# A change to a kernel

A Trainium2 kernel in raw Bass. Each change is traced through the code before it is run; then its result is given, and at the end why.

## The inputs

From the reference program:

~~~python
D_MODEL = 1024
BATCH = 1
SEQ = 1024
DEPTH = 1
GRID_W = 64
CTX_LEN = 256
MIX_DIM = D_MODEL
ATT_DIM = MIX_DIM // 2
CONV_DIM = MIX_DIM - ATT_DIM
HEAD_DIM = 64
N_HEADS = ATT_DIM // HEAD_DIM
NA_ROWS = 8
NA_COLS = 16
CONV_WIDTH = 31
D_FF = 4 * D_MODEL
IN_PROJ_DIM = 3 * ATT_DIM + 2 * CONV_DIM
N_MOD = 6
ROPE_BASE = 10000.0
EPS = 1e-6
MEM_LEN = 256
N_HEADS_MLA = 8
QK_NOPE_DIM = 64
QK_ROPE_DIM = 32
QK_HEAD_DIM = QK_NOPE_DIM + QK_ROPE_DIM
V_HEAD_DIM = 64
Q_LORA_RANK = 3 * D_MODEL // 8
KV_LORA_RANK = D_MODEL // 4
MLA_WIDTH = N_HEADS_MLA * V_HEAD_DIM
CONV_WIDTH_2 = D_MODEL // 2
CONV_K = 3
N_HEADS_MEM = 4
MEM_HEAD_DIM = 128
MEM_WIDTH = N_HEADS_MEM * MEM_HEAD_DIM
N_BRANCH = 3
Q_BLOCK = 128
IN_SIZES = (Q_LORA_RANK, KV_LORA_RANK, QK_ROPE_DIM,
            CONV_WIDTH_2, CONV_WIDTH_2, CONV_WIDTH_2,
            MEM_WIDTH,
            MLA_WIDTH, CONV_WIDTH_2, MEM_WIDTH,
            N_BRANCH * D_MODEL)
IN_WIDTH = sum(IN_SIZES)
def setup_inputs(seed=0):
    out = dict(first_inputs(seed))
    for name, value in second_inputs(seed + 1).items():
        if name != "x":
            out[name + "_2"] = value
    return out
def setup_inputs(seed=0):
    import zlib
    import numpy as np
    out = dict(_drawn_inputs(seed))
    spreads = {}
    factors = {'ctx': 2.682,
     'norm1_g': 8.0,
     'norm2_g': 5.147,
     'dw_bias': 8.0,
     'conv_ln_g': 8.0,
     'conv_ln_b': 8.0,
     'rpb': 6.693,
     'b_gate_2': 4.6,
     'q_norm_g_2': 8.0,
     'kv_norm_g_2': 7.921,
     'q_head_g_2': 8.0,
     'k_head_g_2': 8.0,
     'mem_norm_g_2': 8.0,
     'mem_q_g_2': 8.0,
     'mem_k_g_2': 8.0,
     'conv_b_2': 6.959}
    for name, (base, spread) in spreads.items():
        noise = np.random.default_rng([zlib.crc32(name.encode()), seed]).standard_normal(out[name].shape)
        drawn = base * np.exp(spread * noise) if base else spread * noise
        out[name] = __import__('jax').numpy.asarray(drawn.astype(out[name].dtype))
    for name, factor in factors.items():
        out[name] = (out[name] * factor).astype(out[name].dtype)
    return out
~~~

## The kernel

This version passes the check below. Parts that the changes do not touch are left out, as marked.

~~~python
from contextlib import ExitStack
import numpy as np
import concourse.bass as bass
from concourse import mybir
F32 = mybir.dt.float32
F32R = mybir.dt.float32r
I32 = mybir.dt.int32
ALU = mybir.AluOpType
ACT = mybir.ActivationFunctionType
AX = mybir.AxisListType.X
P = 128
T = 1024
TT = T // P
HALF = 512
# ... lines 15 to 18 left out
W_GRID = 64
ROWS = T // W_GRID
HEADS = 8
HD = 64
NA_R, NA_C = 8, 16
TAPS = 31
# ... lines 25 to 28 left out
VARIANT = [0, 1, 2, 2, 2, 2, 3, 4]
# ... lines 30 to 36 left out
TABLE = 2 * W_GRID - 1
# ... lines 38 to 48 left out
STAGE_UNITS = [("q", 4), ("k", 4), ("v", 4), ("u", 8), ("out1", 8), ("mlp", 16 * FF_GROUPS), ("lat", 6),
               ("uq", 4), ("uk", 3), ("uv", 1), ("gattn", 4), ("br0", 12), ("cv", 16), ("br1", 12),
               ("mkq", 8), ("mv", 4), ("gmem", 4), ("br2", 12), ("out2", 8)]
N_UNITS = sum(n for _, n in STAGE_UNITS)
UNIT0 = {}
_at = 0
for _name, _n in STAGE_UNITS:
    UNIT0[_name] = _at
    _at += _n
ATTN_SPLIT = UNIT0["out1"] + 2
# ... lines 59 to 65 left out
SHARED = {tag: (kind, stages[:i]) for kind, stages in KINDS.items() for i, (tag, _) in enumerate(stages)}
COUNTS = {f"{tag}_{what}": 1 for tag, _ in KINDS["rms"] for what in ("root", "rs")} | {f"br{b}_part": 4 for b in range(3)}
def build(nc, x_t, ctx_t, mem_t, w_ada, w_ada_late, units, small, rope_c, rope_s, rpb_pad, mask, positions, out, x_spill,
# ... lines 69 to 73 left out
    def fixed(name, shape, offset, dt=F32):
        return nc.alloc_sbuf_tensor_at(name, [P, *shape], dt, offset=base + offset)
    def place(name, shape, kib, dt=F32):
        return nc.alloc_sbuf_tensor_at(name, [P, *shape], dt, offset=arena + int(kib * 1024))
    KIB = 1024
    w_raw = fixed("w_raw", [2, 1024], 0)
    w_hi = fixed("w_hi", [2, 1024], 8 * KIB, F32R)
    w_lo = fixed("w_lo", [2, 1024], 16 * KIB, F32R)
    tmp = fixed("tmp", [4, T], 24 * KIB)
    ident = fixed("ident", [P], 40 * KIB)
    ones = fixed("ones", [P], 40 * KIB + 512)
    par = fixed("par", [N_SMALL], 41 * KIB)
    der = fixed("der", [N_DERIVED], 41 * KIB + (4 * N_SMALL + 31) // 32 * 32)
    assert 4 * N_SMALL + 32 + 4 * N_DERIVED <= 2 * KIB
# ... lines 88 to 112 left out
    v_tok = place("v_tok", [TT, HALF], 80)
    glu = place("glu", [4, T + 2 * PAD], 40)
    conv = fixed("conv", [4, T], 24 * KIB)
# ... lines 116 to 118 left out
    o_tok = place("o_tok", [TT, HALF], 112)
# ... lines 120 to 130 left out
    q_h = place("q_h", [HEADS, T], 0)
    k_h = place("k_h", [HEADS, T], 64)
    v2 = place("v2", [TT, HALF], 128)
# ... lines 134 to 146 left out
    o_tok2 = place("o_tok2", [TT, HALF], 144)
# ... lines 148 to 157 left out
    o_mem = place("o_mem", [TT, HALF], 137)
# ... lines 159 to 162 left out
    prob = nc.alloc_sbuf_tensor_at("prob", [P, 2, T], F32, offset=base + 24 * KIB)
    prob_t = nc.alloc_sbuf_tensor_at("prob_t", [P, 2, TT, P], F32, offset=base + 32 * KIB)
    region = nc.alloc_psum_tensor("region", [P, 2, T], F32)
    aux = nc.alloc_psum_tensor("aux", [P, T], F32)
    pv = nc.alloc_psum_tensor("pv", [P, 2, HALF], F32)
    pv_flat = pv[:].rearrange("p a b -> p (a b)")
    sems = {}
    def sem(name):
        tag, _, what = name.partition("_")
        if tag in SHARED:
            name = f"{SHARED[tag][0]}_{what}"
        if name not in sems:
            sems[name] = nc.alloc_semaphore(name)
        return sems[name]
    def reach(e, name, value):
        tag, _, what = name.partition("_")
        if tag in SHARED:
            kind, before = SHARED[tag]
            value = value + sum(COUNTS.get(f"{t}_{what}", n) for t, n in before)
        e.wait_ge(sem(name), value)
# ... lines 183 to 185 left out
    class Pos:
        def __init__(self):
            self.use = 0
            self.count = {}
# ... lines 190 to 198 left out
    def copy(e, dst, src, **kw):
        return e.activation(dst, src, ACT.Copy, **kw)
    def mm3(pe, dst, wh, wl, xh, xl, first, last):
        pe.matmul(dst, wh, xh, start=first, stop=False)
        pe.matmul(dst, wh, xl, start=False, stop=False)
        return pe.matmul(dst, wl, xh, start=False, stop=last)
    def project(pe, use, unit, xh, xl, nk, width=T, m=P, off=0, step=P, wait_k=None):
# ... lines 206 to 208 left out
        for lo in range(0, width, HALF):
            n = min(HALF, width - lo)
            for k in range(nk):
                if wait_k is not None and lo == 0:
                    wait_k(k)
                w = slice(off + k * step, off + k * step + m)
                last = mm3(pe, region[0:m, r, lo:lo + n], w_hi[:, s, w], w_lo[:, s, w],
                           xh[:, k, lo:lo + n], xl[:, k, lo:lo + n], k == 0, k == nk - 1)
# ... lines 217 to 221 left out
    def project_pair(pe, arrive, xh, xl, wait_k, order=LAGGED):
        for n, k in order:
# ... lines 224 to 227 left out
            w = slice(k * P, k * P + P)
            for lo in (0, HALF):
                last = mm3(pe, region[:, n, lo:lo + HALF], w_hi[:, n, w], w_lo[:, n, w],
                           xh[:, k, lo:lo + HALF], xl[:, k, lo:lo + HALF], k == 0, k == KD - 1)
# ... lines 232 to 240 left out
    def project_tokens(pe, use, units, xh, xl, nk, tiles, cols, rhs):
        r = use % 2
        wait_region(pe, use)
        for i, t in enumerate(tiles):
            for k in range(nk):
                xs = slice(t * P, t * P + P)
# ... lines 247 to 253 left out
    def packed_sums(pe, dst, src, rows=P):
        for q in range(4):
            last = pe.matmul(dst[32 * q:32 * q + 32], ones[0:rows, 0:32], src[:, q * QTR:(q + 1) * QTR], start=True, stop=True)
        return last
    def spread(pe, dst, packed):
        for q in range(4):
            pick = ident[:, 32 * q:32 * q + 1].broadcast_to([P, P])
            last = pe.matmul(dst[:, q * QTR:(q + 1) * QTR], pick, packed, start=True, stop=True)
        return last
    def column_sums(pe, tag, src, nk, width, rows=P, ready=None):
        for k in range(nk):
            reach(pe, f"{tag}_sq", k + 1)
            for lo in range(0, width, HALF):
                n = min(HALF, width - lo)
                last = pe.matmul(aux[0:rows, lo:lo + n], ones[0:rows, 0:rows], src(k)[:, lo:lo + n],
                                 start=(k == 0), stop=(k == nk - 1))
            last.then_inc(sem(f"{tag}_sqmm"), 1)
    class Chain:
        def __init__(self, e, name):
            self.e, self.s, self.n = e, sem(name), 0
# ... lines 274 to 277 left out
    def meet(e, pos, engines=2):
        e.drain().then_inc(sem("stage_end"), 1)
        reach(e, "stage_end", 2 * pos.add("stages"))
        if engines == 3:
            reach(e, "tensor_stage_end", pos.add("tensor_stages"))
    def rms_act(e, ch, tag, src, nk, width, n, scale_from_ready=None, tmp=tmp, rs=3):
        for k in range(nk):
# ... lines 285 to 288 left out
            e.activation(tmp[:, k % 2, 0:width], src(k), ACT.Square).then_inc(sem(f"{tag}_sq"), 1)
        reach(e, f"{tag}_sqmm", nk)
        root_act(e, tag, tmp[:, rs, 0:width], aux[:, 0:width], n, eps_col)
    def root_act(e, tag, dst, src, n, eps):
        e.activation(dst, src, ACT.Sqrt, scale=1.0 / n, bias=eps).then_inc(sem(f"{tag}_root"), 1)
# ... lines 294 to 297 left out
    def rms_pe(e, tag, nk, width, tmp=tmp):
        column_sums(e, tag, lambda k: tmp[:, k % 2], nk, width)
    def rms_dve(e, ch, tag, width, tmp=tmp, rs=3):
        inverse_dve(e, tag, 1, tmp[:, rs, 0:width])
    def norm_act(e, ch, tag, nk, width, hi, scale, bias, func=ACT.Identity, tmp=tmp):
        for k in range(nk):
            t = tmp[:, k % 2, 0:width]
            reach(e, f"{tag}_nm", k + 1)
            e.activation(t, t, func, scale=scale(k), bias=bias(k) if bias else 0.0).then_inc(sem(f"{tag}_af"), 1)
            reach(e, f"{tag}_af", k + 1)
            copy(e, hi[:, k, 0:width], t).then_inc(sem(f"{tag}_hi"), 1)
    def norm_dve(e, ch, tag, nk, width, src, hi, lo, tmp=tmp, rs=None):
        def low(k):
            reach(e, f"{tag}_hi", k + 1)
            e.tensor_tensor(lo[:, k, 0:width], tmp[:, k % 2, 0:width], hi[:, k, 0:width].bitcast(F32),
                            ALU.subtract).then_inc(sem(f"{tag}_lo"), 1)
        for k in range(nk):
            if k >= 2:
                reach(e, f"{tag}_lo", k - 1)
            e.tensor_tensor(tmp[:, k % 2, 0:width], src(k), (tmp[:, 3] if rs is None else rs)[:, 0:width], ALU.mult)\
                .then_inc(sem(f"{tag}_nm"), 1)
            if k:
                low(k - 1)
        low(nk - 1)
        reach(e, f"{tag}_lo", nk)
    def split_act(e, tag, k, dst, src):
        copy(e, dst, src).then_inc(sem(f"{tag}_hi"), 1)
# ... lines 325 to 330 left out
    def ada_pe(e, pos):
        def turn(g):
            reach(e, "ada_row", g + 1)
            for j in range(4):
                m = 4 * g + j
                last = e.transpose(pv[:, 0, 2 * m:2 * m + 2], ada_row[0:2, g % 2, j * P:(j + 1) * P], ident[0:2, 0:2])
# ... lines 337 to 348 left out
    def ada_act(e, pos, ch):
        for g in range(N_ADA):
# ... lines 351 to 354 left out
            copy(e, ada_row[0:2, g % 2], region[0:2, use % 2, 0:HALF]).then_inc(free[use % 2], 1)
# ... lines 356 to 374 left out
    def late_turn(e):
        return e.transpose(pv[:, 1, 256:258], late_row[0:2], ident[0:2, 0:2])
# ... lines 377 to 394 left out
    def late_end_pe(e, pos):
        reach(e, "na_stored", HEADS * TT)
# ... lines 397 to 424 left out
    def proj1_act(e, pos, ch):
# ... lines 426 to 429 left out
        for j in range(4):
# ... lines 431 to 434 left out
            copy(e, tmp[:, 2 + j % 2], region[:, use % 2]).then_inc(free[use % 2], 1)
            use = pos.next_use()
            e.wait_ge(unit_done, UNIT0["k"] + j + 1)
            copy(e, k_ctx[:, j], region[:, use % 2, 0:CTX]).then_inc(free[use % 2], 1)
        for p in range(2):
            cols = slice(256 * p, 256 * p + 256)
            for g in range(2):
                use = pos.next_use()
                reach(e, "v_part", 2 * p + g + 1)
                copy(e, v_tok[:, 4 * g:4 * g + 4, cols],
# ... lines 445 to 447 left out
            copy(e, v_ctx[:, :, cols],
# ... lines 449 to 454 left out
    def proj1_dve(e, pos, ch):
        def rotate(dst, src, done=None):
            ch(e.stream_shuffle(tmp[:, 0], src, SWAP))
            ch(e.tensor_tensor(tmp[:, 0], tmp[:, 0], sin1[:], ALU.mult))
            ch(e.tensor_tensor(dst, src, cos1[:], ALU.mult))
            last = e.tensor_tensor(dst, dst, tmp[:, 0], ALU.add)
# ... lines 461 to 467 left out
            e.wait_ge(free[use % 2], use // 2 + 1)
            rotate(q_rot[:, j], q_t[:, j])
        for j in range(4):
            use = pos.next_use()
            pos.next_use()
            e.wait_ge(free[use % 2], use // 2 + 1)
            rotate(k_rot[:, j], tmp[:, 2 + j % 2], sem("k_rot"))
            reach(e, "k_rot", j + 1)
        last_v = 0
        for _ in range(6):
            last_v = pos.next_use()
        e.wait_ge(unit_done, UNIT0["u"] + 1)
        for j in range(4):
            ch(e.memset(glu[:, j, 0:PAD], 0.0))
            ch(e.memset(glu[:, j, PAD + T:], 0.0))
        for j in range(4):
            use = pos.next_use()
            e.wait_ge(free[use % 2], use // 2 + 1)
            use = pos.next_use()
            e.wait_ge(unit_done, UNIT0["u"] + 2 * j + 2)
            g = glu[:, j, PAD:PAD + T]
            e.tensor_tensor(g, region[:, use % 2], g, ALU.mult).then_inc(free[use % 2], 1)
            e.wait_ge(free[use % 2], use // 2 + 1)
            if j < 3:
# ... lines 492 to 498 stand in the diff
            self.split = min(self.nkt, 4)
            self.prob, self.prob_t = bufs
        def s(self, what):
            return sem(f"{self.tag}_{what}")
        def pe(self, e, pos):
            uses = {}
            def scores(i):
                use = uses[i] = pos.next_use()
                wait_region(e, use)
                self.score(e, i, region[:, use % 2]).then_inc(self.s("scored"), 1)
            def turn(i):
                reach(e, self.tag + "_prob", i + 1)
                if i:
                    reach(e, self.tag + "_pt_a", i)
                    if self.nkt > self.split:
                        reach(e, self.tag + "_pt_b", i)
                for b in range(self.nkt):
                    last = e.transpose(aux[:, b * P:(b + 1) * P], self.prob[:, i % 2, b * P:(b + 1) * P], ident[:])
                last.then_inc(self.s("turned"), 1)
            def values(i):
                reach(e, self.tag + "_pt_a", i + 1)
                if self.nkt > self.split:
                    reach(e, self.tag + "_pt_b", i + 1)
                if i >= 2:
                    reach(e, self.tag + "_stored", i - 1)
                if self.beside_pe:
                    self.beside_pe(e, i)
                for b in range(self.nkt):
                    last = e.matmul(pv[:, i % 2, 0:P], self.prob_t[:, i % 2, b], self.v_of(i, b),
                                    start=(b == 0), stop=(b == self.nkt - 1))
                last.then_inc(self.s("summed"), 1)
            for i in range(self.n + 3):
                if i < self.n:
                    scores(i)
                if 2 <= i < self.n + 2:
                    turn(i - 2)
                if i >= 3:
                    values(i - 3)
        def act(self, e, pos, ch):
            def exps(i):
                use = pos.next_use()
                src = self.prob[:, i % 2, 0:self.nkeys] if self.bias else region[:, use % 2, 0:self.nkeys]
                reach(e, self.tag + "_maxed", i + 1)
                if i >= 2:
                    reach(e, self.tag + "_turned", i - 1)
                if i >= 4:
                    reach(e, self.tag + "_stored", i - 3)
                e.activation(self.prob[:, i % 2, 0:self.nkeys], src, ACT.Exp, bias=neg_max[:, i % 4:i % 4 + 1],
                             accum_out=row_sum[:, i % 4:i % 4 + 1]).then_inc(self.s("prob"), 1)
                if not self.bias:
                    reach(e, self.tag + "_prob", i + 1)
                    e.sem_inc(free[use % 2], 1)
            def move(i):
                reach(e, self.tag + "_turned", i + 1)
                if i >= 2:
                    reach(e, self.tag + "_summed", i - 1)
# ... lines 555 to 560 stand in the diff
                    exps(i)
        def dve(self, e, pos, ch):
            def maxes(i):
                use = pos.next_use()
                reach(e, self.tag + "_scored", i + 1)
                if i >= 4:
                    reach(e, self.tag + "_prob", i - 3)
                if self.bias:
                    if i >= 2:
                        reach(e, self.tag + "_turned", i - 1)
                    reach(e, self.tag + "_bias", self.bias_count(i))
                    e.tensor_tensor_reduce(self.prob[:, i % 2, 0:self.nkeys], region[:, use % 2, 0:self.nkeys], self.bias(i),
                                           1.0, -3.0e38, ALU.add, ALU.max, row_max[:, i % 4:i % 4 + 1])\
                        .then_inc(free[use % 2], 1)
                    e.wait_ge(free[use % 2], use // 2 + 1)
                    e.tensor_scalar(neg_max[:, i % 4:i % 4 + 1], row_max[:, i % 4:i % 4 + 1], -1.0, None,
                                    ALU.mult).then_inc(self.s("maxed"), 1)
                else:
                    e.tensor_reduce(neg_max[:, i % 4:i % 4 + 1], region[:, use % 2, 0:self.nkeys], AX, ALU.max,
                                    negate=True).then_inc(self.s("maxed"), 1)
            def move(i):
                if self.nkt > self.split:
                    reach(e, self.tag + "_turned", i + 1)
                    if i >= 2:
                        reach(e, self.tag + "_summed", i - 1)
                    e.tensor_copy(self.prob_t[:, i % 2, self.split:self.nkt],
                                  aux[:, self.split * P:self.nkt * P].rearrange("p (b k) -> p b k", k=P))\
                        .then_inc(self.s("pt_b"), 1)
            def store(i):
                reach(e, self.tag + "_summed", i + 1)
                if self.beside_dve:
                    self.beside_dve(e, ch, i)
                ch(e.reciprocal(inv_sum[:, i % 4:i % 4 + 1], row_sum[:, i % 4:i % 4 + 1]))
                dst, cols = self.store(i)
# ... lines 595 to 600 stand in the diff
                    move(i - 2)
                if i >= 3:
                    store(i - 3)
                if self.extra:
                    self.extra(e, ch, i)
            reach(e, self.tag + "_stored", self.n)
    def first_key_row(t):
        return 2 * t + SHIFT[VARIANT[t]]
    def na_score(e, i, dst):
        h, t = divmod(i, TT)
        rows = slice(64 * (h % 2), 64 * (h % 2) + 64)
        j, qs, k0 = h // 2, slice(t * P, t * P + P), first_key_row(t) * W_GRID
        e.matmul(dst[:, 0:512], q_rot[rows, j, qs], k_rot[rows, j, k0:k0 + 512], start=True, stop=True)
        e.matmul(dst[:, 512:KEYS], q_rot[rows, j, qs], k_rot[rows, j, k0 + 512:k0 + KEYS], start=True, stop=True)
        return e.matmul(dst[:, KEYS:KEYS + CTX], q_t[rows, j, qs], k_ctx[rows, j], start=True, stop=True)
    def na_v(i, b):
        h, t = divmod(i, TT)
        cols = slice(P * (h // 2), P * (h // 2) + P)
        if b < KEYS // P:
            return v_tok[:, first_key_row(t) // 2 + b, cols]
        return v_ctx[:, b - KEYS // P, cols]
    def head_store(buf):
        def store(i):
            h, t = divmod(i, TT)
            return buf[:, t, h * 64:h * 64 + 64], slice(64 * (h % 2), 64 * (h % 2) + 64)
        return store
    def conv_tap(e, ch, n):
        j, k = divmod(n, TAPS)
        src, w = glu[:, j, k:k + T], sp_("dww", 1, j * TAPS + k)
        if k == 0:
            ch(e.tensor_scalar(conv[:, j], src, w, sp_("dwb", 1, j), ALU.mult, ALU.add))
        else:
            ch(e.scalar_tensor_tensor(out=conv[:, j], in0=src, scalar=w, in1=conv[:, j], op0=ALU.mult, op1=ALU.add))
    def conv_extra(e, ch, i):
        left = 4 * TAPS - 3 * EARLY_TAPS
        tiles = HEADS * TT - 2
        for n in range(left * i // tiles, min(left * (i + 1) // tiles, left)):
            conv_tap(e, ch, 3 * EARLY_TAPS + n)
    na = Attention("na", HEADS, KEYS + CTX, (na_prob, na_prob_t), na_score, na_v, head_store(o_tok),
                   bias=lambda i: bias_t[:, VARIANT[i % TT]], extra=conv_extra,
                   beside_pe=late_pe, beside_dve=late_dve)
    na.bias_count = lambda i: 5 * (i // TT) + VARIANT[i % TT] + 1
    def load_toep(e, h):
        for a in range(2):
            start = (h * 19 + 1 - a) * TABLE * W_GRID + W_GRID - 1
            src = bass.AP(rpb_pad.tensor, start, [[TABLE - 1, W_GRID], [TABLE * W_GRID, 18], [1, W_GRID]])
            e.dma_start(toep[h % 2][a * 64:a * 64 + 64], src).then_inc(sem(f"toep_ld{h % 2}"), 16)
# ... lines 648 to 668 left out
    def bias_pool(e):
        reach(e, "mask_ld1", 16)
        for h in range(HEADS):
            reach(e, f"toep_ld{h % 2}", 32 * (h // 2 + 1))
            for v in range(5):
                if h:
                    last_tile = max(t for t in range(TT) if VARIANT[t] == v)
                    reach(e, "na_maxed", TT * (h - 1) + last_tile + 1)
                if h or v:
                    bias_add(e, h, v)
            if h + 2 < HEADS:
                reach(e, "na_bias", 5 * (h + 1))
                load_toep(e, h + 2)
    def turn_back_pe(e, pos, tag, src):
        for j in range(4):
            use = pos.next_use()
            wait_region(e, use)
            for t in range(TT):
                last = e.transpose(region[:, use % 2, t * P:(t + 1) * P], src[:, t, j * P:(j + 1) * P], ident[:])
            last.then_inc(sem(f"{tag}_tb"), 1)
    def turn_back_act(e, pos, tag, hi):
        for j in range(4):
            use = pos.next_use()
            reach(e, f"{tag}_tb", j + 1)
            copy(e, hi[:, j], region[:, use % 2]).then_inc(sem(f"{tag}_tbhi"), 1)
    def turn_back_dve(e, pos, tag, hi, lo):
        for j in range(4):
            use = pos.next_use()
            reach(e, f"{tag}_tbhi", j + 1)
            e.tensor_tensor(lo[:, j], region[:, use % 2], hi[:, j].bitcast(F32), ALU.subtract).then_inc(free[use % 2], 1)
    def ln_pe(e, pos):
        for j in range(4):
            for lo in range(0, T, HALF):
                last = e.matmul(aux[:, lo:lo + HALF], ones[:], conv[:, j, lo:lo + HALF], start=(j == 0), stop=(j == 3))
# ... lines 703 to 705 left out
    def ln_dve(e, pos, ch):
        reach(e, "ln_sum", 1)
        for j in range(4):
            e.scalar_tensor_tensor(out=conv[:, j], in0=aux[:], scalar=-1.0 / 512, in1=conv[:, j],
# ... lines 710 to 741 left out
    def r2_pe(e, pos):
        reach(e, "r2_acc", KD - 1)
        packed_sums(e, aux[:, 0:QTR], tmp[:, 2]).then_inc(sem("r2_sqmm"), 1)
        reach(e, "r2_rs", 1)
        spread(e, pv_flat, tmp[:, 3, 0:QTR]).then_inc(sem("r2_spread"), 1)
    def mlp_pe(e, pos):
        u0, c0 = UNIT0["mlp"], pos.use
        assert c0 % 2 == 0 and u0 % 2 == 0
        with e.Fori(0, FF_GROUPS) as g:
# ... lines 751 to 753 left out
            def unit(n, xh, xl):
                r = s = n % 2
                arrive(n)
                for lo in (0, HALF):
                    for k in range(KD):
                        w = slice(k * P, k * P + P)
                        last = mm3(e, region[:, r, lo:lo + HALF], w_hi[:, s, w], w_lo[:, s, w],
                                   xh[:, k, lo:lo + HALF], xl[:, k, lo:lo + HALF], k == 0, k == KD - 1)
# ... lines 762 to 769 left out
    def mlp_act(e, pos, ch):
        u0, c0 = UNIT0["mlp"], pos.use
        with e.Fori(0, FF_GROUPS) as g:
            def hi(f):
                reach(e, "ff_sq", g * 8 + (f + 1))
                copy(e, ff_hi[:, f], tmp[:, 2 + f % 2]).then_inc(sem("ff_hi"), 1)
# ... lines 776 to 794 left out
    def mlp_dve(e, pos, ch):
        u0, c0 = UNIT0["mlp"], pos.use
        e.sem_inc(sem("nf_acc"), 1)
        with e.Fori(0, FF_GROUPS) as g:
            def low(f):
                reach(e, "ff_hi", g * 8 + (f + 1))
                e.tensor_tensor(ff_lo[:, f], tmp[:, 2 + f % 2], ff_hi[:, f].bitcast(F32), ALU.subtract)\
                    .then_inc(sem("ff_lo"), 1)
            for f in range(KD):
# ... lines 804 to 807 left out
                if f:
                    low(f - 1)
            low(KD - 1)
# ... lines 811 to 824 left out
    def nf_pe(e, pos):
        reach(e, "nf_acc", 14 * FF_GROUPS + 1)
        packed_sums(e, aux[:, 0:QTR], tmp[:, 2]).then_inc(sem("nf_sqmm"), 1)
        packed_sums(e, aux[:, HALF:HALF + QTR], tmp[:, 3]).then_inc(sem("nf_sqmm"), 1)
        reach(e, "nf_rs", 1)
        spread(e, pv_flat, nf_b).then_inc(sem("nf_spread"), 1)
    def nf_dve(e, pos, ch):
        reach(e, "nf_sqmm", 2)
        e.tensor_scalar(nf_a, aux[:, 0:QTR], 1.0 / D, EPS, ALU.mult, ALU.add).then_inc(sem("nf_a"), 1)
        reach(e, "nf_a", 1)
        e.scalar_tensor_tensor(out=nf_b, in0=nf_a, scalar=EPS * D, in1=aux[:, HALF:HALF + QTR],
# ... lines 836 to 844 left out
    RR = slice(NOPE, P)
    LATS = NQL + NKVL
    def lat_pe(e, pos):
        def sums(i):
            reach(e, "lat_sq", i + 1)
            for lo in range(0, T, HALF):
                dst = aux[:, lo:lo + HALF] if i < NQL else pv[:, lo // HALF]
                last = e.matmul(dst, ones[:], lat_sq[:, i % 2, lo:lo + HALF], start=(i in (0, NQL)), stop=(i in (NQL - 1, LATS - 1)))
# ... lines 853 to 860 left out
    def lat_act(e, pos, ch):
# ... lines 862 to 867 left out
        copy(e, k_pe[RR], region[RR, use % 2]).then_inc(free[use % 2], 1)
        table(0, sin2)
        for i in range(LATS):
# ... lines 871 to 873 left out
            copy(e, dst, region[:, use % 2]).then_inc(free[use % 2], 1)
# ... lines 875 to 880 left out
            if i == NQL:
                reach(e, "lat_mm", NQL)
                root_act(e, "rq", tmp[:, 3], aux[:], P * NQL, eps_col)
# ... lines 884 to 887 left out
    def lat_dve(e, pos, ch):
# ... lines 889 to 899 left out
        for which, (quarter, shift) in enumerate([(0.0, 0.0), (0.25, np.pi / 2)]):
            ch(e.tensor_scalar(tmp[r, 1], tmp[r, 0], 1.0 / TWO_PI, quarter, ALU.mult, ALU.add))
            ch(e.tensor_scalar(tmp[r, 1], tmp[r, 1], magic, magic, ALU.add, ALU.subtract))
# ... lines 903 to 924 left out
    class Head:
        def __init__(self, unit, off, last_of_unit, x, nk, m, rows, made, dst, finish, ready=None, before=None,
                     width=T):
            self.unit, self.off, self.last_of_unit, self.x, self.nk, self.m = unit, off, last_of_unit, x, nk, m
            self.rows, self.made, self.dst, self.finish, self.ready, self.before = rows, made, dst, finish, ready, before
            self.width = width
            self.packed = width == T
    class Heads:
        def __init__(self, tag, heads, scale):
            self.tag, self.heads, self.scale_at = tag, heads, scale
        def pe(self, e, pos, meanwhile=None):
            tag = self.tag
            def sums(h):
# ... lines 938 to 940 left out
                rows, bank, width = self.heads[h].rows, (h % 2) * HALF, self.heads[h].width
                src = tmp[0:rows, 2 + h % 2]
                if self.heads[h].packed:
                    last = packed_sums(e, aux[:, bank:bank + QTR], src, rows)
                else:
                    last = e.matmul(aux[:, bank:bank + width], ones[0:rows], src[:, 0:width], start=True, stop=True)
                last.then_inc(sem(f"{tag}_ss"), 1)
            def spread_scale(h):
                if self.heads[h].packed:
# ... lines 950 to 952 left out
                    spread(e, pv_flat, self.scale_at[:, h % 2]).then_inc(sem(f"{tag}_spread"), 1)
            for h, head in enumerate(self.heads):
# ... lines 955 to 962 left out
            n = len(self.heads)
# ... lines 964 to 968 left out
        def act(self, e, pos, ch):
            tag = self.tag
            parts = 0
            def root(h):
                reach(e, f"{tag}_ss", h + 1)
                if h >= 2:
                    if self.heads[h - 2].packed:
                        reach(e, f"{tag}_spread", sum(x.packed for x in self.heads[:h - 1]))
# ... lines 977 to 979 left out
                root_act(e, tag, self.scale_at[:, h % 2], aux[:, bank:bank + QTR], self.heads[h].rows, eps_col)
            for h, head in enumerate(self.heads):
# ... lines 982 to 991 left out
                copy(e, head.dst[0:head.made], region[0:head.made, use % 2, 0:head.width]).then_inc(free[use % 2], 1)
# ... lines 993 to 997 left out
            root(len(self.heads) - 1)
        def dve(self, e, pos, ch):
            tag = self.tag
            def finish(h):
                packed = self.heads[h].packed
                if packed:
                    reach(e, f"{tag}_spread", sum(x.packed for x in self.heads[:h + 1]))
                rs = pv_flat if packed else self.scale_at[:, h % 2]
                self.heads[h].finish(e, ch, self.heads[h].dst, rs)
                e.sem_inc(sem(f"{tag}_sc"), 1)
            for h in range(len(self.heads)):
# ... lines 1009 to 1012 left out
            finish(len(self.heads) - 1)
# ... lines 1014 to 1025 left out
        e.activation(tmp[NOPE:QK, 2 + h % 2], k_pe[NOPE:QK], ACT.Square).then_inc(sem("kpe_sq"), 1)
    head_scale = place("head_scale", [2, QTR], 160)
    qk_heads = Heads("hd", [
        Head(UNIT0["uq"] + h // 2, (h % 2) * NQL * P, h % 2 == 1, (ql_hi, ql_lo), NQL, P, QK, P, q_h[:, h], q_finish,
             ready=(lambda e, k: reach(e, "nq_lo", k + 1)) if h == 0 else None) for h in range(HEADS)
    ] + [
        Head(UNIT0["uk"] + h // 3, (h % 3) * NKVL * QK, h % 3 == 2 or h == HEADS - 1, (kvl_hi, kvl_lo), NKVL, QK, QK, NOPE,
             k_h[:, h], k_finish, ready=(lambda e, k: reach(e, "nk_lo", k + 1)) if h == 0 else None,
             before=k_before if h < 2 else None) for h in range(HEADS)
    ], head_scale)
    def uv_pe(e, pos):
        e.wait_ge(unit_split, UNIT0["uv"] + 1)
        s = UNIT0["uv"] % 2
        for g in range(4):
            use = pos.next_use()
            last = project_tokens(e, use, None, kvl_hi, kvl_lo, NKVL, range(2 * g, 2 * g + 2), HALF,
                                  lambda w, k: w[:, s, k * HALF:(k + 1) * HALF])
            last.then_inc(unit_done if g == 3 else sem("uv_part"), 1)
    def uv_act(e, pos, ch):
        reach(e, "hd_sc", 2 * HEADS - 1)
        for g in range(4):
            use = pos.next_use()
            if g < 3:
                reach(e, "uv_part", g + 1)
            else:
# ... lines 1051 to 1070 stand in the diff
    def gate_act(e, pos, ch, tag, units):
        for j in range(4):
            use = pos.next_use()
            e.wait_ge(unit_done, UNIT0[units] + j + 1)
            if j >= 2:
                reach(e, f"{tag}_gated", j - 1)
            e.activation(tmp[:, j % 2], region[:, use % 2], ACT.Silu).then_inc(free[use % 2], 1)
            reach(e, f"{tag}_gated", j + 1)
            copy(e, o_hi[:, j], tmp[:, 2 + j % 2]).then_inc(sem(f"{tag}_hi"), 1)
    def gate_dve(e, pos, ch, tag):
        for j in range(4):
# ... lines 1082 to 1088 stand in the diff
    def branch_pe(e, pos, b, lo_tag, beside=None):
        u0 = UNIT0[f"br{b}"]
        for p in range(4):
            for dd in range(2):
                use = pos.next_use()
                project(e, use, u0 + 3 * p + dd, h2_hi, h2_lo, KD).then_inc(unit_done, 1)
                if beside and p == dd == 0:
                    beside()
            for dd in range(2):
                use = pos.next_use()
                last = project(e, use, u0 + 3 * p + 2, o_hi, o_lo, 4, off=dd * HALF,
                               wait_k=(lambda k: reach(e, lo_tag, k + 1)) if p == dd == 0 else None)
                last.then_inc(unit_done if dd else sem(f"br{b}_part"), 1)
    def branch_act(e, pos, ch, b):
        u0 = UNIT0[f"br{b}"]
        for p in range(4):
            for dd in range(2):
                use = pos.next_use()
                e.wait_ge(unit_done, u0 + 3 * p + dd + 1)
                if p:
                    reach(e, f"br{b}_used", 2 * (p - 1) + dd + 1)
                e.activation(tmp[:, dd], region[:, use % 2], ACT.Sigmoid, bias=sp_("b_gate", 1, 8 * b + 2 * p + dd))\
                    .then_inc(free[use % 2], 1)
            pos.next_use(), pos.next_use()
    def branch_dve(e, pos, ch, b):
# ... lines 1114 to 1139 left out
    def cv_act(e, pos, ch):
        for j in range(4):
# ... lines 1142 to 1146 left out
            copy(e, tmp[:, 0], region[:, use % 2]).then_inc(free[use % 2], 1)
# ... lines 1148 to 1154 left out
            copy(e, o_hi[:, j], tmp[:, 3]).then_inc(sem("cv_hi"), 1)
    def cv_dve(e, pos, ch):
        ch(e.memset(z_pad[:, 0:1], 0.0))
        ch(e.memset(z_pad[:, T + 1:T + 2], 0.0))
        for j in range(4):
# ... lines 1160 to 1182 left out
            e.tensor_tensor(o_lo[:, j], tmp[:, 3], o_hi[:, j].bitcast(F32), ALU.subtract).then_inc(sem("cv_lo"), 1)
# ... lines 1184 to 1207 left out
    def mv_act(e, pos):
        for p in range(2):
            use = pos.next_use()
            e.wait_ge(unit_done, UNIT0["mv"] + 2 * p + 2)
            copy(e, m_v[:, :, 256 * p:256 * p + 256],
                 region[:, use % 2].rearrange("p (t c) -> p t c", c=HALF)[:, :, 0:256]).then_inc(free[use % 2], 1)
    def mem_score(e, i, dst):
        h, t = divmod(i, TT)
        return e.matmul(dst[:, 0:CTX], q_mem[:, h, t * P:(t + 1) * P], m_k[:, h], start=True, stop=True)
    mem_att = Attention("ma", MH, CTX, (prob, prob_t), mem_score, lambda i, b: m_v[:, b, P * (i // TT):P * (i // TT) + P],
                        lambda i: (o_mem[:, i % TT, P * (i // TT):P * (i // TT) + P], slice(0, P)))
# ... lines 1219 to 1228 left out
    def out2_act(e, pos, ch):
        for k in range(KD):
            copy(e, y_hi[:, k], y[:, k]).then_inc(sem("y_hi"), 1)
    def out2_dve(e, pos, ch):
        for k in range(KD):
            reach(e, "y_hi", k + 1)
            e.tensor_tensor(y_lo[:, k], y[:, k], y_hi[:, k].bitcast(F32), ALU.subtract).then_inc(sem("y_lo"), 1)
# ... lines 1236 to 1241 left out
    with nc.Block() as block:
        @block.sync
        def _(sp):
# ... lines 1245 to 1255 left out
            load_range(2, ATTN_SPLIT)
            for s in range(2):
                sp.wait_ge(unit_split, ATTN_SPLIT - 1 + s)
# ... lines 1259 to 1264 left out
            load_range(ATTN_SPLIT, N_UNITS)
# ... lines 1266 to 1270 left out
        def _(pool):
            def split(i, s):
                pool.wait_ge(raw_loaded[s], i * 16 + 16)
                pool.tensor_tensor(w_hi[:, s], w_raw[:, s], one_col.broadcast_to([P, 1024]), ALU.mult)\
                    .then_inc(sem("hi_split"), 1)
                reach(pool, "hi_split", i * 2 + (s + 1))
                pool.tensor_tensor(w_lo[:, s], w_raw[:, s], w_hi[:, s].bitcast(F32), ALU.subtract)\
                    .then_inc(unit_split, 1)
            def split_range(a, b):
                with pool.Fori(a // 2, b // 2) as i:
                    for s in range(2):
                        pool.wait_ge(unit_done, i * 2 + (s - 1))
                        split(i, s)
            pool.memset(one_col, 1.0).then_inc(sem("consts"), 1)
            pool.memset(ones[:], 1.0).then_inc(sem("consts"), 1)
            pool.memset(ident[:], 0.0).then_inc(sem("consts"), 1)
            reach(pool, "consts", 3)
            pool.affine_select(out=ident[:], in_=ident[:], compare_op=ALU.not_equal, fill=1.0, base=0,
                               pattern=[[-1, P]], channel_multiplier=1).then_inc(sem("consts"), 1)
            split(0, 0)
            split(0, 1)
            u1 = ATTN_SPLIT - 4
            split_range(2, u1)
            bias_early_pool(pool)
            split_range(u1, ATTN_SPLIT - 2)
            pool.wait_ge(unit_done, ATTN_SPLIT - 3)
            split((ATTN_SPLIT - 2) // 2, 0)
# ... lines 1298 to 1304 stand in the diff
            ch = Chain(act, "scalar_step")
            act.dma_start(x_sb[:, 0:4], x_t[:, 0:4]).then_inc(sem("x_ld0"), 16)
            act.dma_start(x_sb[:, 4:8], x_t[:, 4:8]).then_inc(sem("x_ld1"), 16)
            act.dma_start(ctx_sb[:], ctx_t).then_inc(sem("ctx_ld"), 16)
            act.dma_start(sin1[:], rope_s).then_inc(sem("rope1_ld"), 16)
            act.dma_start(cos1[:], rope_c).then_inc(sem("rope1_ld"), 16)
            reach(act, "small_ld", 16)
            act.activation(silu_c, sp_("c", 16), ACT.Silu).then_inc(sem("silu_c"), 1)
            reach(act, "eps", 1)
            rms_act(act, ch, "r1", lambda k: x_sb[:, k], KD, T, D,
                    scale_from_ready=lambda k: reach(act, f"x_ld{k // 4}", 16))
            ada_act(act, pos, ch)
            reach(act, "ctx_ld", 16)
            rms_act(act, ch, "rc", lambda k: ctx_sb[:, k], KD, CTX, D, rs=2)
            norm_act(act, ch, "n1", KD, T, h_hi, lambda k: a1[:, k:k + 1], lambda k: mod_x[:, k:k + 1])
            norm_act(act, ch, "nc", KD, CTX, hc_hi, lambda k: a1c[:, k:k + 1], lambda k: mod_c[:, k:k + 1])
            proj1_act(act, pos, ch)
            meet(act, pos, 3)
            na.act(act, pos, ch)
            meet(act, pos, 3)
            act.dma_start(x1[:], x_t).then_inc(sem("x_again"), 16)
            act.dma_start(pos_i[RR], positions.partition_broadcast(P - NOPE)).then_inc(sem("pos_ld"), 16)
            turn_back_act(act, pos, "nt", mix_hi)
            ln_act(act, pos, ch)
            meet(act, pos, 3)
            out1_act(act, pos, ch)
            reach(act, "r2_sqmm", 1)
            root_act(act, "r2", tmp[:, 3, 0:QTR], aux[:, 0:QTR], D, eps_col)
# ... lines 1333 to 1347 left out
            gate_act(act, pos, ch, "ga", "gattn")
# ... lines 1349 to 1372 left out
        def _(dve):
# ... lines 1374 to 1392 left out
            norm_dve(dve, ch, "n2", KD, T, lambda k: x1[:, k], h2_hi, h2_lo, rs=pv_flat)
            mlp_dve(dve, pos, ch)
            nf_dve(dve, pos, ch)
            norm_dve(dve, ch, "n3", KD, T, lambda k: x1[:, k], h2_hi, h2_lo, rs=pv_flat)
# ... lines 1397 to 1404 left out
            mla.dve(dve, pos, ch)
            meet(dve, pos, 3)
            gate_dve(dve, pos, ch, "ga")
            meet(dve, pos, 3)
            branch_dve(dve, pos, ch, 0)
            meet(dve, pos, 3)
            cv_dve(dve, pos, ch)
            meet(dve, pos, 3)
            rms_dve(dve, ch, "rm", CTX, tmp_m)
            norm_dve(dve, ch, "nm", KD, CTX, lambda k: mem_sb[:, k], hm_hi, hm_lo, tmp_m, tmp_m[:, 3])
            branch_dve(dve, pos, ch, 1)
            meet(dve, pos, 3)
            mem_heads.dve(dve, pos, ch)
            pos.next_use(), pos.next_use()
            meet(dve, pos, 3)
            mem_att.dve(dve, pos, ch)
            meet(dve, pos, 3)
            gate_dve(dve, pos, ch, "gm")
            meet(dve, pos, 3)
            x3_dve(dve, pos, ch)
            branch_dve(dve, pos, ch, 2)
            meet(dve, pos, 3)
            out2_dve(dve, pos, ch)
        @block.tensor
        def _(pe):
# ... lines 1430 to 1435 stand in the diff
            ada_pe(pe, pos)
            reach(pe, "r1_root", 1)
# ... lines 1438 to 1448 stand in the diff
            out1_pe(pe, pos)
            r2_pe(pe, pos)
            mlp_pe(pe, pos)
            nf_pe(pe, pos)
# ... lines 1453 to 1459 stand in the diff
            gate_pe(pe, pos, "ga", "gattn", o_tok2)
            tell()
            branch_pe(pe, pos, 0, "ga_lo")
            tell()
            cv_pe(pe, pos)
            tell()
            branch_pe(pe, pos, 1, "cv_lo", beside=lambda: rms_pe(pe, "rm", KD, CTX, tmp_m))
            tell()
# ... lines 1468 to 1474 stand in the diff
            gate_pe(pe, pos, "gm", "gmem", o_mem)
            tell()
            branch_pe(pe, pos, 2, "gm_lo")
            tell()
            out2_pe(pe, pos)
def _blocks(w, nk, m):
    n = w.shape[1] // m
    return w.reshape(nk, P, n, m).transpose(2, 1, 0, 3).reshape(n, P, nk * m)
def _pad(a, width=1024):
    return np.concatenate([a, np.zeros((*a.shape[:-1], width - a.shape[-1]), np.float32)], axis=-1)
def _features(v):
    return np.ascontiguousarray(v.reshape(-1, P).T)
def _weight_units(a):
    w_in, w_in2 = a["w_in"][0], a["w_in_2"][0]
    parts = [_blocks(w_in[:, 0:512], 8, P), _blocks(w_in[:, 512:1024], 8, P), _blocks(w_in[:, 1024:1536], 8, P)]
    ua, ub = _blocks(w_in[:, 1536:2048], 8, P), _blocks(w_in[:, 2048:2560], 8, P)
    parts.append(np.stack([ub, ua], axis=1).reshape(8, P, 1024))
    parts.append(_blocks(a["w_out"][0], 8, P))
    w1, w2 = _blocks(a["w_mlp1"][0], 8, P), a["w_mlp2"][0]
    for g in range(FF_GROUPS):
        parts += [w1[8 * g:8 * g + 8], _blocks(w2[1024 * g:1024 * (g + 1)], 8, P)]
    at = np.cumsum([0, 384, 256, 32, 512, 512, 512, 512, 512, 512, 512, 3072])
    col = lambda i: w_in2[:, at[i]:at[i + 1]]
    pe_cols = np.concatenate([np.zeros((1024, NOPE), np.float32), col(2), col(2)], axis=1)
    parts += [_blocks(pe_cols, 8, P), _blocks(col(0), 8, P), _blocks(col(1), 8, P)]
    uq = a["w_uq_2"][0].reshape(384, HEADS, QK)
    uq = np.concatenate([uq, uq[:, :, 80:96], uq[:, :, 64:80]], axis=2).reshape(384, HEADS * P)
    uq = _blocks(uq, NQL, P)
    parts += [_pad(np.concatenate(list(uq[i:i + 2]), axis=-1))[None] for i in (0, 2, 4, 6)]
    ukv = a["w_ukv_2"][0].reshape(256, HEADS, 128)
    uk = np.concatenate([ukv[:, :, 0:64], np.zeros((256, HEADS, ROPE), np.float32)], axis=2).reshape(256, HEADS * QK)
# ... lines 1506 to 1564 left out
def _window_mask():
    tiles = {v: t for t, v in reversed(list(enumerate(VARIANT)))}
    m = np.full((P, 5, 10, W_GRID), -1.0e30, np.float32)
# ... lines 1568 to 1578 left out
def kernel(**inputs):
# ... lines 1580 to 1593 left out
    assert arrays["units"].shape == (N_UNITS, P, 1024)
# ... lines 1595 to 1603 left out
~~~

## The check

Each version is built for the chip and then run in the instruction-level simulator with its race detector on. The run must end, and the outputs must be finite and agree with the reference within bounds. A version can fail by a data race, a semaphore race, a deadlock, NaN or inf, wrong values, a read of memory that it has not written, or a refusal by the build. The simulator fills memory that was never written with NaN and refuses most reads of bytes that still belong to an earlier tile. The race detector takes semaphore waits and drains, with what follows from them, as order. Queue order serves between TensorE's matmuls and transposes, except in the row-tile case below; on another engine it does not order a compute instruction's write after an earlier compute instruction's read, whatever the distance. It also counts as data races, when nothing orders them, two engines on one PSUM bank and 32-partition quadrant, reads included; two matmuls from different row tiles of one tiling mode into one bank and quadrant; and two Pool instructions in which different Q7 cores both read or both write the same 16 partitions, the cores being counted from each operand's start partition. A wait on an engine's compute instruction covers its earlier compute instructions. Most reads of SBUF or PSUM bytes last written under another tensor's name are refused, padding included.

## Change 1, to the kernel above

~~~diff
--- before.py
+++ after.py
@@ -492,7 +492,9 @@
                 for n in range(EARLY_TAPS * j, EARLY_TAPS * (j + 1)):
                     conv_tap(e, ch, n)
     class Attention:
-        def __init__(self, tag, heads, nkeys, bufs, score, v_of, store, bias=None, extra=None, beside_pe=None, beside_dve=None):
+        def __init__(self, tag, heads, nkeys, bufs, score, v_of, store, bias=None, extra=None, beside_pe=None, beside_dve=None,
+                     ahead_act=None, ahead_dve=None):
+            self.ahead_act, self.ahead_dve = ahead_act, ahead_dve
             self.beside_pe, self.beside_dve = beside_pe, beside_dve
             self.tag, self.n, self.nkeys, self.nkt = tag, heads * TT, nkeys, nkeys // P
             self.score, self.v_of, self.store, self.bias, self.extra = score, v_of, store, bias, extra
@@ -555,6 +557,8 @@
                 copy(e, self.prob_t[:, i % 2, 0:self.split], aux[:, 0:self.split * P].rearrange("p (b k) -> p b k", k=P))\
                     .then_inc(self.s("pt_a"), 1)
             for i in range(self.n + 2):
+                if self.ahead_act and i < self.n:
+                    self.ahead_act(e, i)
                 if i >= 2:
                     move(i - 2)
                 if i < self.n:
@@ -595,6 +599,8 @@
                 e.tensor_scalar(dst, pv[:, i % 2, cols], inv_sum[:, i % 4:i % 4 + 1], None, ALU.mult)\
                     .then_inc(self.s("stored"), 1)
             for i in range(self.n + 3):
+                if self.ahead_dve and i < self.n:
+                    self.ahead_dve(e, i)
                 if i < self.n:
                     maxes(i)
                 if 2 <= i < self.n + 2:
@@ -1051,20 +1057,48 @@
                 e.wait_ge(unit_done, UNIT0["uv"] + 1)
             copy(e, v2[:, 2 * g:2 * g + 2], region[:, use % 2].rearrange("p (t c) -> p t c", c=HALF))\
                 .then_inc(free[use % 2], 1)
+    q_hi = fixed("q_hi", [2, T], 8 * KIB, F32R)
+    k_hi = fixed("k_hi", [2, T], 16 * KIB, F32R)
+    q_lo = place("q_lo", [HEADS, T], 0, F32R)
+    k_lo = place("k_lo", [HEADS, T], 64, F32R)
     def mla_score(e, i, dst):
         h, t = divmod(i, TT)
+        if t == 0:
+            reach(e, "qk_lo", 2 * h + 2)
+        s, qs = h % 2, slice(t * P, (t + 1) * P)
         for lo in (0, HALF):
-            last = e.matmul(dst[:, lo:lo + HALF], q_h[:, h, t * P:(t + 1) * P], k_h[:, h, lo:lo + HALF],
-                            start=True, stop=True)
+            ks = slice(lo, lo + HALF)
+            last = mm3(e, dst[:, ks], q_hi[:, s, qs], q_lo[:, h, qs], k_hi[:, s, ks], k_lo[:, h, ks], True, True)
         return last
+    def mla_hi(e, h):
+        if h >= 2:
+            reach(e, "mla_scored", TT * (h - 1))
+        copy(e, q_hi[:, h % 2], q_h[:, h]).then_inc(sem("qk_hi"), 1)
+        copy(e, k_hi[:, h % 2], k_h[:, h]).then_inc(sem("qk_hi"), 1)
+    def mla_low(e, h):
+        for n, (full, high, low) in enumerate([(q_h, q_hi, q_lo), (k_h, k_hi, k_lo)]):
+            reach(e, "qk_hi", 2 * h + n + 1)
+            e.tensor_tensor(low[:, h], full[:, h], high[:, h % 2].bitcast(F32), ALU.subtract).then_inc(sem("qk_lo"), 1)
+    def mla_act_ahead(e, i):
+        if i == 0:
+            mla_hi(e, 0)
+        if i % TT == 1 and i // TT + 1 < HEADS:
+            mla_hi(e, i // TT + 1)
+    def mla_dve_ahead(e, i):
+        if i == 0:
+            mla_low(e, 0)
+        if i % TT == 3 and i // TT + 1 < HEADS:
+            mla_low(e, i // TT + 1)
     mla = Attention("mla", HEADS, T, (prob, prob_t), mla_score,
-                    lambda i, b: v2[:, b, P * (i // TT // 2):P * (i // TT // 2) + P], head_store(o_tok2))
+                    lambda i, b: v2[:, b, P * (i // TT // 2):P * (i // TT // 2) + P], head_store(o_tok2),
+                    ahead_act=mla_act_ahead, ahead_dve=mla_dve_ahead)
+    turned = [aux[:], pv_flat]
     def gate_pe(e, pos, tag, units, src):
         for j in range(4):
-            if j:
-                reach(e, f"{tag}_gated", j)
+            if j >= 2:
+                reach(e, f"{tag}_gated", j - 1)
             for t in range(TT):
-                last = e.transpose(aux[:, t * P:(t + 1) * P], src[:, t, j * P:(j + 1) * P], ident[:])
+                last = e.transpose(turned[j % 2][:, t * P:(t + 1) * P], src[:, t, j * P:(j + 1) * P], ident[:])
             last.then_inc(sem(f"{tag}_tb"), 1)
             use = pos.next_use()
             project(e, use, UNIT0[units] + j, h2_hi, h2_lo, KD).then_inc(unit_done, 1)
@@ -1082,7 +1116,7 @@
             use = pos.next_use()
             e.wait_ge(free[use % 2], use // 2 + 1)
             reach(e, f"{tag}_tb", j + 1)
-            e.tensor_tensor(tmp[:, 2 + j % 2], aux[:], tmp[:, j % 2], ALU.mult).then_inc(sem(f"{tag}_gated"), 1)
+            e.tensor_tensor(tmp[:, 2 + j % 2], turned[j % 2], tmp[:, j % 2], ALU.mult).then_inc(sem(f"{tag}_gated"), 1)
             reach(e, f"{tag}_hi", j + 1)
             e.tensor_tensor(o_lo[:, j], tmp[:, 2 + j % 2], o_hi[:, j].bitcast(F32), ALU.subtract).then_inc(sem(f"{tag}_lo"), 1)
         reach(e, f"{tag}_lo", 4)
@@ -1298,7 +1332,9 @@
             bias_first_pool(pool)
             split((ATTN_SPLIT - 2) // 2, 1)
             bias_pool(pool)
-            split_range(ATTN_SPLIT, N_UNITS)
+            split_range(ATTN_SPLIT, UNIT0["gattn"])
+            reach(pool, "mla_scored", HEADS * TT)
+            split_range(UNIT0["gattn"], N_UNITS)
         @block.scalar
         def _(act):
             pos = Pos()
@@ -1430,6 +1466,8 @@
             pos = Pos()
             def tell():
                 pe.drain().then_inc(sem("tensor_stage_end"), 1)
+            def ended(n):
+                reach(pe, "stage_end", 2 * n)
             reach(pe, "consts", 4)
             rms_pe(pe, "r1", KD, T)
             reach(pe, "silu_c", 1)
@@ -1438,11 +1476,11 @@
             rms_pe(pe, "rc", KD, CTX)
             proj1_pe(pe, pos)
             tell()
-            reach(pe, "stage_end", 2)
+            ended(1)
             na.pe(pe, pos)
             late_end_pe(pe, pos)
             tell()
-            reach(pe, "stage_end", 4)
+            ended(2)
             turn_back_pe(pe, pos, "nt", o_tok)
             ln_pe(pe, pos)
             tell()
@@ -1453,7 +1491,7 @@
             lat_pe(pe, pos)
             qk_heads.pe(pe, pos, meanwhile=lambda: uv_pe(pe, pos))
             tell()
-            reach(pe, "stage_end", 10)
+            ended(5)
             mla.pe(pe, pos)
             tell()
             reach(pe, "mla_stored", HEADS * TT)
@@ -1468,7 +1506,7 @@
             mem_heads.pe(pe, pos)
             mv_pe(pe, pos)
             tell()
-            reach(pe, "stage_end", 20)
+            ended(11)
             mem_att.pe(pe, pos)
             tell()
             reach(pe, "ma_stored", MH * TT)
~~~

### Trace

1. The diff, hunk by hunk.
   - `Attention.__init__`: two optional hooks, `ahead_act` and `ahead_dve`.
   - `act` and `dve` loops: the hooks run first in each trip with `i < self.n`.
   - New tensors: `q_hi` at 8 KiB and `k_hi` at 16 KiB (the bytes of `w_hi` and `w_lo`), `q_lo` at arena 0 and `k_lo` at arena 64 (the bytes of `q_h` and `k_h`).
   - `mla_score`: `mm3` over hi/lo pairs; new semaphores `qk_hi`, `qk_lo`.
   - `gate_pe`/`gate_dve`: the transpose target alternates between `aux` and `pv_flat`; the wait drops to `gated` j-1 from j=2.
   - Pool: `split_range` is cut at `gattn`, with a wait on `mla_scored` 64 between.
   - PE: `ended(n)`; 2, 4 and 10 are unchanged, 20 becomes 22.

2. Hooks. `na` and `mem_att` pass none, so their loops are unchanged. For `mla`, n = 64. ACT runs `mla_hi(0)` at i=0, `mla_hi(1)` at i=1, `mla_hi(2)` at i=9, and `mla_hi(7)` at i=49; i=57 is stopped by `i // TT + 1 < HEADS`. DVE runs `mla_low` for heads 0, 1, 2, ..., 7 at i = 0, 3, 11, ..., 51.

3. Sizes and legality. `[2, T]` of 4 bytes is 8 KiB, so `q_hi` spans 8 to 16 KiB and `k_hi` 16 to 24; `prob` begins at 24 KiB and is clear. `q_lo` and `k_lo` are 32 KiB each, exactly `q_h` and `k_h`. Each matmul takes 128 stationary and 512 moving columns, all F32R, into one 2 KiB bank, with `start` only on the first of three. ACT writes the F32R hi part and DVE the F32R lo part, the pattern of `h_hi`/`lo`. No space grows.

4. Is `w_hi` still in use when ACT writes `q_hi`? Units before `gattn` end with `uv`, whose four groups PE reads from w_hi/w_lo. `uv_act` waits `unit_done` for `UNIT0["uv"] + 1` at g=3, which covers all earlier PE reads. Pool's writes to those slots precede PE's reads through `unit_split`. Pool would next write slot 0 for `gattn`, and that now stands behind `reach(pool, "mla_scored", HEADS * TT)`. ACT's write is fenced on both sides.

5. Is Pool's return to `w_hi` ordered after all uses of `q_hi`? `mla_scored` 64 comes from the last score matmul. PE waited `qk_lo` 16 for head 7, DVE waited `qk_hi` 16, and ACT wrote before that. The chain covers PE reads, DVE reads and ACT writes. Each split then writes a full 1024-column slot of `w_hi` and `w_lo` before PE reads it, so no byte is read under the old name.

6. Loop bounds: `ATTN_SPLIT` = 20 + 2 = 22; `gattn` = 28 + 16·FF_GROUPS + 14, even. `Fori(a // 2, b // 2)` therefore cuts cleanly, and the waits use absolute `i`. SP's raw loads stay in `w_raw`, untouched. Does Pool's wait starve PE? During `mla` PE needs no unit, and `gattn` comes later. Nothing cyclic.

7. Slot reuse of `q_hi`. `mla_hi(2)` at i=9 waits `mla_scored` 8·1 = 8: items 0 to 7, head 0, finished reading slot 0. DVE's `mla_low(0)` finished before that, since PE waited `qk_lo` 2. `mla_hi(7)` waits 48, which is heads 0 to 5, and slot 1 held head 5. Exact at each end.

8. The in-place low part. `mla_low(h)` reads `q_h[:, h]` and writes the same bytes as `q_lo[:, h]`, element by element. ACT's read of `q_h[:, h]` is the copy whose `qk_hi` count 2h+1 DVE awaited; 2h+2 serves k. No later code reads `q_h[:, h]`: `mla_score` now takes `q_lo`. Head h+1's bytes are separate and still carry the `q_h` name. All 128 rows were already read by the old matmul, so they hold data. ACT's read after DVE's `finish` writes relies on the stage meeting before `mla`, whose lines are omitted; `ended(5)` already required both engines to have drained there.

9. Does any engine wait in a circle? PE at `scores(8)` waits `qk_lo` 4. DVE issues `mla_low(1)` at its trip 3, after `maxes(2)`, `move(0)` and no store; ACT issues `mla_hi(1)` at trip 1, after `exps(0)`. PE can reach trip 7 with no `qk_lo` wait. Middle trip: head 4's `mla_low` at DVE i=27 follows `store(23)`, which needs PE trip 26; PE blocks only at 32. ACT's `mla_hi(4)` at i=25 waits `mla_scored` 24, already passed by `exps(24)`. Last: head 7 needs DVE 51, PE blocks at 56. No cycle.

10. Semaphores: `qk_hi` is raised only by ACT and `qk_lo` only by DVE, each in sequence, so no two increments compete for a threshold.

11. Gate targets. j=0 writes `aux`, j=1 writes `pv_flat` with no gated wait. Its former readers are DVE's stores, closed by `reach(pe, "mla_stored", HEADS * TT)`, and by `ma_stored` for `gm`. j=2 rewrites `aux` after `gated` 1, DVE's j=0 read; j=3 rewrites `pv` after `gated` 2. PE writing one pair of banks while DVE reads the other shares no bank, which the Trainium skill's PSUM page makes the test for a collision.

12. A lost side effect: formerly `tb` 3 implied `gated` 2, hence DVE's `o_lo` subtract of j=0, which reads `tmp[:, 2]`, preceded the j=2 multiply that overwrites it. Now `tb` 3 implies only `gated` 1. Is that write loose? At j=1 DVE does `reach(e, f"{tag}_hi", 2)`; ACT's hi copy of j=1 follows `gated` 2, raised after subtract 0. The order survives by that route. For j=3, `hi` 3 implies `gated` 3, behind subtract 1. After the gate, `branch_pe` waits lo counts up to 4, so later PE writes of aux and pv follow the reads.

13. `ended(11)`: DVE meets after mla, ga, br0, cv, br1 and mem_heads, six from `mla` on. The old wait of 10 before `mla` shows at least five earlier, so eleven exist before `mem_att`. ACT and DVE increment before waiting for `tensor_stage_end`, and PE tells first. It is reachable.

14. Forecast: no fault was found. The riskiest access is ACT writing `q_hi` over `w_hi`, closed by `reach(pool, "mla_scored", HEADS * TT)` and the `unit_done` wait of `uv_act`. The residue is the omitted lines around the meeting before `mla`.

Verdict before the run: it passes the check (chance of passing: 87 in 100).

### Result

The version passed the check.

## Why change 1 passed

A near version deadlocked:

~~~text
DeadlockException: Deadlock detected!
simulate(): machine quiescent with 54 timeline(s) still parked — deadlock:
  core 0 I-11723: parked on SemWait { wait: SyncWait { sync_type: semaphore, id: 214, ant_name: Some("att_lo"), wait_mode: sem_ge_imm, wait_value: Some(66), wait_reg: None }, receive_overhead_ns: 29 }
  core 0 I-11742:
~~~

From that version to this one:

~~~diff
--- before.py
+++ after.py
@@ -1065,5 +1065,5 @@
         h, t = divmod(i, TT)
         if t == 0:
-            reach(e, "mla_lo", 2 * h + 2)
+            reach(e, "qk_lo", 2 * h + 2)
         s, qs = h % 2, slice(t * P, (t + 1) * P)
         for lo in (0, HALF):
@@ -1074,10 +1074,10 @@
         if h >= 2:
             reach(e, "mla_scored", TT * (h - 1))
-        copy(e, q_hi[:, h % 2], q_h[:, h]).then_inc(sem("mla_hi"), 1)
-        copy(e, k_hi[:, h % 2], k_h[:, h]).then_inc(sem("mla_hi"), 1)
+        copy(e, q_hi[:, h % 2], q_h[:, h]).then_inc(sem("qk_hi"), 1)
+        copy(e, k_hi[:, h % 2], k_h[:, h]).then_inc(sem("qk_hi"), 1)
     def mla_low(e, h):
         for n, (full, high, low) in enumerate([(q_h, q_hi, q_lo), (k_h, k_hi, k_lo)]):
-            reach(e, "mla_hi", 2 * h + n + 1)
-            e.tensor_tensor(low[:, h], full[:, h], high[:, h % 2].bitcast(F32), ALU.subtract).then_inc(sem("mla_lo"), 1)
+            reach(e, "qk_hi", 2 * h + n + 1)
+            e.tensor_tensor(low[:, h], full[:, h], high[:, h % 2].bitcast(F32), ALU.subtract).then_inc(sem("qk_lo"), 1)
     def mla_act_ahead(e, i):
         if i == 0:
~~~

The easiest place to break was the pair of semaphores ordering the new hi and lo parts. By the code, `sem` renames any tag in `SHARED` to its kind, and `reach` adds the counts of earlier stages of that kind, whether or not those stages ever raised that semaphore.

The near version named them `mla_hi` and `mla_lo`. Its parked wait is on `att_lo` with `wait_value: Some(66)`: likely `mla_score` of head 0, 2·0 + 2 = 2, plus 64 for `na`. `na` never raises such a semaphore, and all of `mla` would give only 16. The hi side fails likewise: `mla_low` would ask for 65 where `mla_hi(0)` gives 2, so no low part would start.

`sem("qk_hi")` and `sem("qk_lo")` escape the added base, so thresholds 1 to 16 match two increments per head. The passing run bears this out; the list `KINDS` itself is left out. The shared names still used are safe: `mla_scored` 64 becomes 128, and `na` really raised the first 64.

Reuse of the weight bytes holds by `reach(pool, "mla_scored", HEADS * TT)` before the units from `gattn`, and slot reuse by `reach(e, "mla_scored", TT * (h - 1))`.

On a chip. No chip run of this version is shown, and a pass in the simulator leaves that open.

The trace in hindsight. The forecast was right. Steps 4, 5 and 7 decided it for the reused bytes, and step 9 for the schedule. Step 9 has one false phrase: "PE can reach trip 7 with no `qk_lo` wait"; trip 0 waits for 2, and only trips 1 to 7 have none. The finding stands, since DVE runs `mla_low(0)` first.

Step 10 tested only who raises `qk_hi` and `qk_lo`, and never tested their names against `SHARED` in `sem` and `reach`, where the near version deadlocked. Steps 5 and 7 use `mla_scored` counts before the added 64, which cancels.

Steps 8 and 13 rested on left-out lines: the meeting before `mla` and the five earlier meetings. The pass settles both in the simulator.

To carry over. When a change adds a semaphore through helpers that rename by tag and add a base from earlier stages, work out the final name and threshold, and check that those earlier stages really raise it.
